# A change to a kernel

A Trainium2 kernel in raw Bass. Each change is traced through the code before it is run; then its result is given, and at the end why.

## The inputs

From the reference program:

~~~python
D_MODEL = 1024
BATCH = 1
SEQ = 256
DEPTH = 2
LRU_WIDTH = D_MODEL // 2
LRU_HEADS = 8
LRU_HEAD_DIM = LRU_WIDTH // LRU_HEADS
CONV_WIDTH = 4
LRU_C = 8.0
RWKV_WIDTH = D_MODEL // 2
RWKV_HEAD_DIM = 64
RWKV_HEADS = RWKV_WIDTH // RWKV_HEAD_DIM
DECAY_LORA = 64
AAA_LORA = 64
GATE_LORA = 128
RWKV_IN = 3 * RWKV_WIDTH + DECAY_LORA + AAA_LORA + GATE_LORA
EVEN_IN = 2 * LRU_WIDTH + RWKV_IN
GN_EPS = 64e-5
DIFF_HEAD_DIM = 64
DIFF_HEADS = D_MODEL // (2 * DIFF_HEAD_DIM)
DIFF_V_DIM = 2 * DIFF_HEAD_DIM
QKV_DIM = 2 * DIFF_HEADS * 2 * DIFF_HEAD_DIM + DIFF_HEADS * DIFF_V_DIM
ROPE_DIM = DIFF_HEAD_DIM // 4
ROPE_THETA = 500000.0
Q_BLOCK = 128
FFN_DIM = 2816
N_EXPERTS = 8
TOP_K = 2
EXPERT_DIM = 3584
RMS_EPS = 1e-6
F32 = jnp.float32
GRID_W = 64
CTX_LEN = 256
QBLK = 128
ROPE_THETA_2 = 10000.0
EPS = 1e-6
POOL_GROUPS = 4
POOL_CH = 64
POOL_DIM = POOL_GROUPS * POOL_CH
POOL_WINDOWS = (2, 4, 8, 16)
HEAD_DIM = 64
GQA_HEADS = 12
GQA_KV_HEADS = 4
MLA_HEADS = 8
MLA_V = 64
def setup_inputs(seed=0):
    out = dict(first_inputs(seed))
    for name, value in second_inputs(seed + 1).items():
        if name != "x":
            out[name + "_2"] = value
    return out
def setup_inputs(seed=0):
    import zlib
    import numpy as np
    out = dict(_drawn_inputs(seed))
    spreads = {}
    factors = {'e_gate_a_b': 8.0,
     'e_gate_x_b': 8.0,
     'e_k_k': 4.963,
     'e_k_a': 2.825,
     'e_gn_w': 3.714,
     'e_gn_b': 3.824,
     'o_k_norm': 3.162,
     'o_lambda_q1': 2.693,
     'o_subln': 3.998,
     'ctx_2': 3.295,
     'l0_ada_b_2': 4.057,
     'l0_norm_mix_2': 5.975,
     'l0_norm_ffn_2': 2.684,
     'l0_pool_scale_2': 5.824,
     'l0_q_gain_2': 8.0,
     'l0_k_gain_2': 8.0,
     'l1_ada_b_2': 4.533,
     'l1_norm_mix_2': 8.0,
     'l1_norm_ffn_2': 2.964,
     'l1_mla_q_a_gain_2': 8.0,
     'l1_mla_kv_a_gain_2': 8.0,
     'l1_mla_w_uq_2': 4.619,
     'l1_mla_q_gain_2': 8.0,
     'l1_mla_k_gain_2': 8.0,
     'l1_na_q_gain_2': 8.0,
     'l1_na_k_gain_2': 8.0,
     'l1_na_rpb_2': 40.765}
    for name, (base, spread) in spreads.items():
        noise = np.random.default_rng([zlib.crc32(name.encode()), seed]).standard_normal(out[name].shape)
        drawn = base * np.exp(spread * noise) if base else spread * noise
        out[name] = jnp.asarray(drawn.astype(out[name].dtype))
    for name, factor in factors.items():
        out[name] = (out[name] * factor).astype(out[name].dtype)
    return out
~~~

## The kernel

This version passes the check below. Parts that the changes do not touch are left out, as marked.

~~~python
import math
import numpy as np
import concourse.bass as bass
from concourse import mybir
from contextlib import ExitStack
P = 128
D = 1024
KD = D // P
T = 256
NT = T // P
F_FFN = 2816
N_EXP = 8
F_EXP = 3584
RING = 4
SLOT = 3 * D
FBLK = 128
NB_FFN = F_FFN // FBLK
NB_EXP = F_EXP // FBLK
# ... lines 19 to 46 left out
G_EXP = NB_EXP // RING
assert FIRST["l0_in"] % RING == 0 and NB_EXP % RING == 0
CAP = P
MAX_VISITS = N_EXP + 3
# ... lines 51 to 75 left out
def program(nc, x_in, ctx_in, pos_in, pack_in, const_in, band_in, bias_in, stream_in, out):
# ... lines 77 to 83 left out
    MUL, ADD, SUB, MAX, MIN = ALU.mult, ALU.add, ALU.subtract, ALU.max, ALU.min
    ctx = ExitStack()
    with ctx:
# ... lines 87 to 103 left out
        psum = ctx.enter_context(nc.psum_tensor("psum", [P, 8, 512], f32))
        sems = {}
        def sem(name):
            if name not in sems:
                sems[name] = ctx.enter_context(nc.semaphore(name))
            return sems[name]
        w_ready = [sem(f"w_ready{r}") for r in range(RING)]
        w_used = [sem(f"w_used{r}") for r in range(RING)]
        e_ready = [sem(f"expert_ready{r}") for r in range(RING)]
        e_used = [sem(f"expert_used{r}") for r in range(RING)]
# ... lines 114 to 120 left out
        def vec(name, i=0, n=1):
            o = PACK[name][0] + i
            return pack[:, o:o + n]
# ... lines 124 to 126 left out
        def cst(name):
            o, n = CONST[name]
            return const[:, o:o + n]
        ident = cst("ident")
# ... lines 131 to 137 left out
        O_XN, O_HT, O_W = 0, 2048, 6144
        xn = ar(O_XN, 2048, "p (j d) -> p j d", j=NT)
        hT = ar(O_HT, 4096, "p (k t) -> p k t", k=KD)
        counts = {}
        def step(eng, ins, name):
            ins.then_inc(sem(name), 1)
            counts[name] = counts.get(name, 0) + 1
            eng.wait_ge(sem(name), counts[name])
        def slot_ready(pe, n):
            pe.wait_ge(w_ready[n % RING], 16 * (n // RING + 1))
        def slot_used(eng, n):
            eng.wait_ge(w_used[n % RING], n // RING + 1)
# ... lines 150 to 172 left out
        def norm_dve(dve, k, src, gain, shift, off, meanwhile=None):
            for j in range(NT):
                step(dve, dve.tensor_tensor_reduce(xn[:, j, :], src[:, j, :], src[:, j, :], 1.0, 0.0, MUL, ADD,
                                                   ss[:, j:j + 1]), "dve_step")
            rstd = inverse_root_dve(dve, ss, D)
            dve.tensor_scalar(xn[:, 0, :], src[:, 0, :], rstd[:, 0:1], None, MUL)
            step(dve, dve.tensor_scalar(xn[:, 1, :], src[:, 1, :], rstd[:, 1:2], None, MUL), "norm_xn")
            if meanwhile:
                meanwhile()
            for c in range(KD):
# ... lines 183 to 187 left out
                if c == KD // 2 - 1:
                    ins.then_inc(sem("norm_half"), 1)
            step(dve, ins, "norm_hT")
        def norm_pe(pe, k):
            pe.wait_ge(sem("norm_xn"), k + 1)
            for c in range(KD):
                for j in range(NT):
                    ins = pe.transpose(psum[:, c // 2, (c % 2) * T + j * P:(c % 2) * T + j * P + P],
                                       xn[:, j, c * P:(c + 1) * P], ident)
# ... lines 197 to 202 left out
        x_hi, x_lo = [parts(o, 2048, "p (k t) -> p k t", k=KD) for o in (0, 27648)]
        def blocks(name, n, bank, o, ready, used, hi, lo):
# ... lines 205 to 207 left out
            return {"name": name, "n": n, "bank": bank, "ready": ready, "used": used, "x_hi": hi, "x_lo": lo,
                    "silu": pair(o), "h": pair(o + 2 * n), "h_hi": h_hi, "h_lo": h_lo}
        def place(ph, t0, b0, i, it):
            return (ph + i) % RING, it + (t0 + (ph + i) // RING), it * RING + (b0 + i)
        def turns(nb):
            return (nb - 4) // RING, 2 + (nb - 4) // RING * RING
        def gate_up_pe(pe, f, at, i):
            r, turn, blk = at
            s, n, b = f["name"], f["n"], i % 2
            pe.wait_ge(sem(s + "_w_lo"), blk + 1)
            if i >= 2:
                pe.wait_ge(sem(s + "_h"), blk - 1)
            for part in range(2):
                for k in range(KD):
# ... lines 222 to 226 left out
                    ins = pe.matmul(dst, lo, f["x_hi"][:, k, :], start=False, stop=(k == KD - 1))
            ins.then_inc(sem(s + "_gu"), 1)
        def down_pe(pe, f, at, i, first, last):
            r, turn, blk = at
            s, b, tiles = f["name"], i % 2, f["n"] // P
            pe.wait_ge(sem(s + "_h"), blk + 1)
            pe.wait_ge(f["used"][r], turn + 1)
            for j in range(tiles):
                for hf in range(2):
                    dst = psum[:, f["bank"] - 2 * tiles + 2 * j + hf, :]
# ... lines 237 to 240 left out
                    ins = pe.matmul(dst, h_lo, hi, start=False, stop=last)
            ins.then_inc(sem(s + "_dn"), 1)
        def blocks_pe(pe, f, ph, t0, b0, nb, spread):
            def gu(i, it=0):
                gate_up_pe(pe, f, place(ph, t0, b0, i, it), i)
            def dn(i, it=0):
                down_pe(pe, f, place(ph, t0, b0, i, it), i, i == 0, i == nb - 1)
            loops, tail = turns(nb)
            gu(0)
            gu(1)
            dn(0)
            if spread:
                spread()
            with pe.Fori(0, loops) as it:
                for u in range(RING):
                    gu(2 + u, it)
                    dn(1 + u, it)
            for i in range(tail, nb):
                gu(i)
                dn(i - 1)
            dn(nb - 1)
        def split_act(act, f, at, i):
            r, turn, blk = at
            act.wait_ge(f["ready"][r], turn * 16 + 16)
# ... lines 265 to 272 stand in the diff
            s, b = f["name"], i % 2
            act.wait_ge(sem(s + "_gu"), blk + 1)
            if i >= 2:
                act.wait_ge(sem(s + "_h"), blk - 1)
            act.activation(f["silu"][:, b, :], psum[:, f["bank"] + b, 0:f["n"]], ACT.Silu).then_inc(sem(s + "_silu"), 1)
        def blocks_act(act, f, ph, t0, b0, nb):
            def at(i, it=0):
                return place(ph, t0, b0, i, it)
            def stage(i, it=0):
                silu_act(act, f, at(i, it), i)
                if i + 2 < nb:
                    split_act(act, f, at(i + 2, it), i + 2)
            loops, tail = turns(nb)
            stage(0)
            stage(1)
            with act.Fori(0, loops) as it:
                for u in range(RING):
                    stage(2 + u, it)
            for i in range(tail, nb):
                stage(i)
        def split_dve(dve, f, at, i):
            r, turn, blk = at
            for part in range(3):
                o = part * D
                hi, lo = [w[:, i % 2, o:o + D] if part < 2 else d[:, i % 4, :] for w, d in ((w_hi, d_hi), (w_lo, d_lo))]
                dve.wait_ge(sem(f["name"] + "_w_hi"), blk * 3 + (part + 1))
                ins = dve.tensor_tensor(lo, slot_of[r][:, o:o + D], hi.bitcast(f32), SUB)
                if part == 1:
                    ins.then_inc(sem(f["name"] + "_w_lo"), 1)
            ins.then_inc(f["used"][r], 1)
        def hidden_dve(dve, f, at, i):
            r, turn, blk = at
            s, n, b = f["name"], f["n"], i % 2
            dve.wait_ge(sem(s + "_silu"), blk + 1)
# ... lines 307 to 309 left out
            dve.wait_ge(sem(s + "_h_hi"), blk + 1)
            dve.tensor_tensor(f["h_lo"][:, b, :], f["h"][:, b, :], f["h_hi"][:, b, :].bitcast(f32), SUB)\
               .then_inc(sem(s + "_h"), 1)
        def blocks_dve(dve, f, ph, t0, b0, nb, spread):
            def at(i, it=0):
                return place(ph, t0, b0, i, it)
            def stage(i, it=0):
                hidden_dve(dve, f, at(i, it), i)
                if i + 2 < nb:
                    split_dve(dve, f, at(i + 2, it), i + 2)
            loops, tail = turns(nb)
            stage(0)
            stage(1)
            if spread:
                spread()
            with dve.Fori(0, loops) as it:
                for u in range(RING):
                    stage(2 + u, it)
            for i in range(tail, nb):
                stage(i)
        swiglu = blocks("ffn", T, 4, O_W, w_ready, w_used, x_hi, x_lo)
        def ffn_at(name, q, i):
            return place(FIRST[name] % RING, FIRST[name] // RING, q * NB_FFN, i, 0)
# ... lines 333 to 336 left out
        def ffn_act(act, k, q, name):
            n0 = FIRST[name]
            split_act(act, swiglu, ffn_at(name, q, 0), 0)
            act.wait_ge(sem("norm_tr"), 4 * k + 4)
            for half, ready in ((slice(0, 4), "norm_half"), (slice(4, 8), "norm_hT")):
                act.wait_ge(sem(ready), k + 1)
                act.activation(x_hi[:, half, :], hT[:, half, 0:T], ACT.Copy).then_inc(sem("x_hi"), 1)
            split_act(act, swiglu, ffn_at(name, q, 1), 1)
            blocks_act(act, swiglu, n0 % RING, n0 // RING, q * NB_FFN, NB_FFN)
        def ffn_norm_dve(dve, k, q, name, src, gain, shift, also=None):
            def ahead():
                split_dve(dve, swiglu, ffn_at(name, q, 0), 0)
                if also:
                    also()
            norm_dve(dve, k, src, gain, shift, 0, ahead)
        def ffn_dve(dve, q, name, spread=None):
            n0 = FIRST[name]
            for half in range(2):
                ks = slice(4 * half, 4 * half + 4)
                dve.wait_ge(sem("x_hi"), 2 * q + half + 1)
                ins = dve.tensor_tensor(x_lo[:, ks, :], hT[:, ks, 0:T], x_hi[:, ks, :].bitcast(f32), SUB)
            ins.then_inc(sem("x_lo"), 1)
            split_dve(dve, swiglu, ffn_at(name, q, 1), 1)
            blocks_dve(dve, swiglu, n0 % RING, n0 // RING, q * NB_FFN, NB_FFN, spread)
            dve.wait_ge(sem("ffn_dn"), (q + 1) * NB_FFN)
        def add_tokens(dve, dst, scale_row=None, tmp=None):
            for j in range(NT):
                src = psum[:, 2 * j:2 * j + 2, :].rearrange("p b n -> p (b n)")
                if scale_row is not None:
# ... lines 366 to 368 left out
        def out_proj_pe(pe, n0, lhs, tiles):
            for s in range(3):
                slot_ready(pe, n0 + s)
                w = slot_of[(n0 + s) % RING]
                for k in range(3 * s, min(3 * s + 3, KD)):
                    for j in range(tiles):
                        for hf in range(2):
                            o = (k - 3 * s) * D + hf * 512
                            ins = pe.matmul(psum[:, 2 * j + hf, :], lhs[:, k, j * P:(j + 1) * P], w[:, o:o + 512],
                                            start=(k == 0), stop=(k == KD - 1))
                ins.then_inc(w_used[(n0 + s) % RING], 1)
        ADA_0 = [0, 2, 4, 7, 10, 11, ADA_SLOTS - ADA_LATE, ADA_SLOTS]
        cond_z = ar(25600, KD * 254, "p (k n) -> p k n", k=KD)
        ada_rows = ar(27648, P)
        def ada_act(act):
            act.wait_ge(sem("pack_in"), 32)
            act.activation(scT, vec("cond", 0, 16), ACT.Silu).then_inc(sem("ada_silu"), 1)
        def ada_z_dve(dve):
            step(dve, dve.memset(cond_z, 0.0), "dve_step")
            step(dve, dve.tensor_copy(cond_z[:, :, 126:128], scT.rearrange("p (k n) -> p k n", k=KD)), "ada_z")
# ... lines 389 to 391 left out
        def ada_pe(pe, l, s0, s1):
# ... lines 393 to 396 left out
            for s in range(s0, s1):
# ... lines 398 to 400 left out
                for c in range(3 * s, 3 * s + 3):
                    for k in range(KD):
                        o = k * COLS + (c - 3 * s) * P
                        ins = pe.matmul(psum[:, 6 + l, 0:P], cond_z[:, k, 126 - 2 * c:254 - 2 * c], w[:, o:o + P],
                                        start=(c in starts and k == 0), stop=(c + 1 in ends and k == KD - 1))
                ins.then_inc(w_used[n % RING], 1)
        def ada_rows_act(act, l, slots=ADA_SLOTS):
            slot_used(act, ada_slot(l, slots - 1))
            act.activation(ada_rows, psum[:, 6 + l, 0:P], ACT.Copy).then_inc(sem("ada_rows"), 1)
# ... lines 410 to 413 left out
        def ada_tr_pe(pe, l):
            pe.wait_ge(sem("ada_rows"), l + 2)
            pe.transpose(psum[:, 6 + l, P:2 * P], ada_rows, ident).then_inc(sem("ada_tr"), 1)
        def ada_mods_dve(dve, l):
            dve.wait_ge(sem("ada_tr"), l + 1)
            b = vec(f"l{l}_ada_b_2", 0, 48).unsqueeze(2).to_broadcast([P, 48, 2])
# ... lines 420 to 474 left out
            def S(ins, name="dve_step"):
                step(dve, ins, name)
# ... lines 477 to 496 left out
            def S(ins, name="dve_step"):
                step(dve, ins, name)
# ... lines 499 to 533 left out
        def lru_act(act):
# ... lines 535 to 546 left out
            act.activation(u2, u1, ACT.Sigmoid, scale=2.0 * math.sqrt(2.0 / math.pi)).then_inc(sem("lru_act"), 1)
        def rwkv_in_dve(dve):
            def S(ins, name="dve_step"):
                step(dve, ins, name)
# ... lines 551 to 587 left out
        def rwkv_in_act(act):
# ... lines 589 to 604 left out
            act.activation(t4, t4, ACT.Exp, scale=-1.0).then_inc(sem("rw_exps"), 1)
# ... lines 606 to 708 left out
        def rwkv_tile_act(act, j):
# ... lines 710 to 715 left out
            for l in range(1, 6):
                for g in range(2):
                    act.wait_ge(sem("inv_y"), (6 * j + l) * 2 + g + 1)
                    act.activation(Yb[:, 4 * g:4 * g + 4, :], psum[:, 4 * g, :].rearrange("p (h t) -> p h t", h=4),
                                   ACT.Copy).then_inc(sem("inv_yc"), 1)
            act.wait_ge(sem("rw_gv"), j + 1)
            act.activation(GVb, psum[:, 3, :], ACT.Copy).then_inc(sem("rw_gvev"), 1)
            act.wait_ge(sem("rw_uw"), j + 1)
            act.activation(WTb, psum[:, 0, :].rearrange("p (c t) -> p c t", c=4), ACT.Copy)
            act.activation(Ub, psum[:, 7, :], ACT.Copy).then_inc(sem("rw_uwev"), 1)
        def rwkv_tile_dve(dve, j):
            def S(ins, name="dve_step"):
                step(dve, ins, name)
# ... lines 729 to 785 left out
            def S(ins, name="dve_step"):
                step(dve, ins, name)
# ... lines 788 to 814 left out
        def piece_act(act, f, i):
# ... lines 816 to 823 left out
            act.activation(hi, src, ACT.Copy).then_inc(sem("piece_hi"), 1)
        def piece_dve(dve, f, i):
            src, hi, lo = piece(f, i)
            dve.wait_ge(sem("piece_hi"), f["piece0"] + i + 1)
            dve.tensor_tensor(lo, src, hi.bitcast(f32), SUB).then_inc(sem("piece_lo"), 1)
# ... lines 829 to 900 left out
        junk = sm("junk", 64)
# ... lines 902 to 906 left out
        def diff_cols_dve(dve):
            def S(ins, name="dve_step"):
                step(dve, ins, name)
            S(dve.tensor_copy(posf, pos_i[:, :]))
            for j in range(NT):
                S(dve.tensor_scalar(rp_a[:, 8 * j:8 * j + 8], cst("freq"), posf[:, j:j + 1], None, MUL))
# ... lines 913 to 930 left out
            S(dve.tensor_tensor(nlam, lam2[:, 1:2], lam2[:, 0:1], SUB))
# ... lines 932 to 937 left out
        def diff_dve(dve):
            def S(ins, name="dve_step"):
                step(dve, ins, name)
            for half in range(2):
                ks = slice(4 * half, 4 * half + 4)
                dve.wait_ge(sem("px_hi"), half + 1)
                dve.tensor_tensor(x_lo[:, ks, :], hT[:, ks, 0:T], x_hi[:, ks, :].bitcast(f32), SUB)\
# ... lines 945 to 948 left out
            for s in range(N_QKV):
                for i in next_pieces(qkv_split, s):
                    piece_dve(dve, qkv_split, i)
                if s in (2, 3, 5, 6):
# ... lines 953 to 960 left out
                    if j:
                        dve.sem_inc(sem("df_rope"), 1)
            dve.wait_ge(sem("heads_tr"), 2)
            S(dve.tensor_copy(dKT, psum[:, 4:8, :].rearrange("p b (c t) -> p (b c) t", c=2)), "k_fm")
            for n in range(4):
# ... lines 966 to 969 left out
                mask = cst("causal").unsqueeze(1).to_broadcast([P, 8, P])
# ... lines 971 to 984 left out
            dve.sem_inc(sem("df_on"), 1)
# ... lines 986 to 990 left out
        def diff_act(act):
            act.wait_ge(sem("norm_tr"), 12)
            for half, ready in ((slice(0, 4), "norm_half"), (slice(4, 8), "norm_hT")):
                act.wait_ge(sem(ready), 3)
                act.activation(x_hi[:, half, :], hT[:, half, 0:T], ACT.Copy).then_inc(sem("px_hi"), 1)
# ... lines 996 to 998 left out
            act.activation(dQT, psum[:, 0:4, :].rearrange("p b (c t) -> p (b c) t", c=2), ACT.Copy)\
               .then_inc(sem("q_fm"), 1)
            for n in range(4):
# ... lines 1002 to 1010 left out
                act.activation(dAT[:, :, 0:nb, :], src[:, :, 0:nb, :], ACT.Copy).then_inc(sem("df_tev"), 1)
            root_act(act, 16)
            ada_rows_act(act, 1)
        def diff_pe(pe):
            split_proj_pe(pe, qkv_split)
            for part in range(2):
                pe.wait_ge(sem("df_rope"), part + 1)
                pe.wait_ge(sem("qkv_ev"), N_QKV - 1 + part)
                for c in range(8):
                    for j in range(NT):
                        at = (c % 2) * T + j * P
                        ins = pe.transpose(psum[:, 4 * part + c // 2, at:at + P],
                                           qkv[:, j, part * D + c * P:part * D + (c + 1) * P], ident)
# ... lines 1024 to 1026 left out
            for n in range(4):
# ... lines 1028 to 1040 left out
                for hl in range(4):
                    for b in range(j + 1):
                        at = (hl % 2) * T + b * P
                        ins = pe.transpose(psum[:, 4 + hl // 2, at:at + P], dA[:, hl, b * P:(b + 1) * P], ident)
# ... lines 1045 to 1054 left out
            for c in range(8):
                for j in range(NT):
                    at = (c % 2) * T + j * P
                    ins = pe.transpose(psum[:, c // 2, at:at + P], dO[:, j, c * P:(c + 1) * P], ident)
# ... lines 1059 to 1063 left out
        top = sm("top", 16)
        topf = sm("topf", 4)
        gts = sm("gts", 4)
        oneh = sm("oneh", 8)
        over, rank = sm("over", 8), sm("rank", 8)
        topi = sb("topi", 16, u32)
        plan_i = ar(9888, 16).bitcast(i32)
        plan_f = sm("plan_f", 16)
        xe = ar(6144, KD * CAP, "p (k s) -> p k s", k=KD)
        pick = ar(7168, NT * CAP, "p (j s) -> p j s", j=NT)
        give = ar(7424, NT * CAP, "p (j s) -> p j s", j=NT)
        giveT = ar(7680, NT * CAP, "p (j t) -> p j t", j=NT)
        oute = ar(7936, D)
        before = ar(8960, P)
        NV = MAX_VISITS + 1
# ... lines 1079 to 1085 stand in the diff
        pick_tmp = ar(9872, 16)
        def moe_count(eng):
            eng.wait_ge(sem("moe_plan"), 1)
            return eng.value_load(plan_i[0:1, 0:1], min_val=N_EXP, max_val=MAX_VISITS)
        def moe_gather_pe(pe, v):
            pe.wait_ge(sem("moe_pick"), v + 1)
            for half in range(2):
                for c in range(4):
                    k = 4 * half + c
                    for j in range(NT):
# ... lines 1096 to 1106 stand in the diff
                hi, lo = [w[:, b, 0:2 * D].rearrange("p (g c n) -> p g c n", g=2, c=KD)[:, :, k, :] for w in (w_hi, w_lo)]
# ... lines 1108 to 1116 stand in the diff
            pe.transpose(psum[:, 6 + i % 2, 2 * P:3 * P], e_h[:, i % 2, :], ident).then_inc(sem("moe_tr"), 1)
        def moe_down_pe(pe, at, i):
            r, turn, blk = at
            b = i % 2
            pe.wait_ge(sem("moe_h"), blk + 1)
            pe.wait_ge(e_used[r], turn + 1)
            for hf in range(2):
                dst = psum[:, 4 + hf, :]
                hi, lo = [d[:, i % 4, hf * 512:(hf + 1) * 512] for d in (d_hi, d_lo)]
                pe.matmul(dst, eh_hi[:, b, :], hi, start=(i == 0), stop=False)
                pe.matmul(dst, eh_hi[:, b, :], lo, start=False, stop=False)
                ins = pe.matmul(dst, eh_lo[:, b, :], hi, start=False, stop=(i == NB_EXP - 1))
            ins.then_inc(sem("moe_dn"), 1)
        def moe_pe(pe):
            pe.wait_ge(sem("norm_hT"), 4)
            for j in range(NT):
                for k in range(KD):
                    ins = pe.matmul(psum[:, 6, 8 * j:8 * j + 8], hT[:, k, j * P:(j + 1) * P],
                                    mat("router")[:, 8 * k:8 * k + 8], start=(k == 0), stop=(k == KD - 1))
            ins.then_inc(sem("moe_routed"), 1)
            pe.wait_ge(sem("moe_sel"), 1)
            for j in range(NT):
                for hf in range(2):
                    pe.matmul(psum[:, 2 * j + hf, :], giveT[:, 0, :], x_tm[:, j, hf * 512:(hf + 1) * 512],
                              start=True, stop=False)
            pe.matmul(psum[:, 7, 0:8], before, sel[:, :, 0], start=True, stop=True)
            pe.matmul(psum[:, 7, 8:16], cst("ones"), sel[:, :, 0], start=True, stop=False)
            pe.matmul(psum[:, 7, 8:16], before, sel[:, :, 1], start=False, stop=True)
            for j in range(NT):
# ... lines 1146 to 1183 stand in the diff
                                    start=False, stop=True)
            ins.then_inc(sem("moe_sum"), 1)
        def moe_xe_act(act, v):
            act.wait_ge(sem("moe_gather"), 2 * v + 2)
            for dst in (xe, xe_hi):
                for c in range(4, 8):
                    ins = act.activation(dst[:, c, :], psum[:, 7, (c - 4) * CAP:(c - 3) * CAP], ACT.Copy,
                                         scale=vec("o_ln_ffn", c))
            ins.then_inc(sem("moe_xe_hi"), 1)
        def moe_silu_act(act, at, i):
            r, turn, blk = at
            act.wait_ge(sem("moe_gu"), blk + 1)
            act.activation(e_silu[:, i % 2, :], psum[:, 6 + i % 2, 0:FBLK], ACT.Silu).then_inc(sem("moe_silu"), 1)
        def moe_hi_act(act, at, i):
            r, turn, blk = at
            act.wait_ge(sem("moe_tr"), blk + 1)
            act.activation(eh_hi[:, i % 2, :], psum[:, 6 + i % 2, 2 * P:3 * P], ACT.Copy).then_inc(sem("moe_h_hi"), 1)
        def moe_act(act):
# ... lines 1202 to 1230 stand in the diff
                dve.tensor_scalar(give[:, j, :], cst("iota"), vpos[:, at], vwgt[:, at], ALU.is_equal, MUL)
                ins = dve.tensor_scalar(pick[:, j, :], cst("iota"), vpos[:, at], vsel[:, at], ALU.is_equal, MUL)
            ins.then_inc(sem("moe_pick"), 1)
        def moe_xe_dve(dve, v):
            dve.wait_ge(sem("moe_gather"), 2 * v + 1)
            gain = vec("o_ln_ffn", 0, 4).unsqueeze(2).to_broadcast([P, 4, CAP])
            for dst in (xe, xe_hi):
                ins = dve.tensor_tensor(dst[:, 0:4, :], psum[:, 6, :].rearrange("p (c s) -> p c s", c=4), gain, MUL)
            ins.then_inc(sem("moe_xe_own"), 1)
            dve.wait_ge(sem("moe_xe_own"), v + 1)
            dve.wait_ge(sem("moe_xe_hi"), v + 1)
            dve.tensor_tensor(xe_lo, xe, xe_hi.bitcast(f32), SUB).then_inc(sem("moe_xe"), 1)
        def moe_hidden_dve(dve, at, i):
# ... lines 1244 to 1251 stand in the diff
            b = i % 2
            dve.wait_ge(sem("moe_h_hi"), blk + 1)
            dve.tensor_tensor(eh_lo[:, b, :], psum[:, 6 + b, 2 * P:3 * P], eh_hi[:, b, :].bitcast(f32), SUB)\
               .then_inc(sem("moe_h"), 1)
        def moe_plan_dve(dve):
            def S(ins, name="dve_step"):
                step(dve, ins, name)
            iota8 = cst("iota")[:, 0:N_EXP]
            S(dve.tensor_scalar(before, cst("causal"), 0.0, None, ALU.is_lt))
            S(dve.memset(giveT[:, 0, :], 0.0))
            dve.wait_ge(sem("moe_routed"), 1)
            S(dve.tensor_copy(logit, psum[:, 6, 0:16]))
            for j in range(NT):
                S(dve.max(top[:, 8 * j:8 * j + 8], logit[:, 8 * j:8 * j + 8]))
                S(dve.max_index(topi[:, 8 * j:8 * j + 8], top[:, 8 * j:8 * j + 8], logit[:, 8 * j:8 * j + 8]))
                S(dve.tensor_copy(topf[:, 2 * j:2 * j + 2], topi[:, 8 * j:8 * j + 2]))
                S(dve.tensor_tensor(gts[:, 2 + j:3 + j], top[:, 8 * j + 1:8 * j + 2], top[:, 8 * j:8 * j + 1], SUB),
# ... lines 1269 to 1287 left out
            for e in range(1, N_EXP):
                S(dve.tensor_tensor(rank[:, e:e + 1], rank[:, e - 1:e], over[:, e - 1:e], ADD))
            S(dve.tensor_tensor(plan_f[:, 0:1], rank[:, 7:8], over[:, 7:8], ADD))
            S(dve.tensor_scalar(plan_f[:, 0:1], plan_f[:, 0:1], float(N_EXP), None, ADD))
            for dst, src in ((vsel, sel), (vpos, pos), (vwgt, wgt)):
                S(dve.memset(dst[:, 2 * N_EXP:2 * NV], 0.0))
                S(dve.tensor_copy(dst[:, 0:2 * N_EXP], src.rearrange("p e j -> p (e j)")))
            S(dve.tensor_copy(plan_f[:, 1:9], iota8))
            for n in range(MAX_VISITS - N_EXP):
                S(dve.scalar_tensor_tensor(oneh, rank, float(n), over, ALU.is_equal, MUL))
                S(dve.tensor_tensor_reduce(pick_tmp[:, 0:8], oneh, iota8, 1.0, 0.0, MUL, ADD,
                                           plan_f[:, 9 + n:10 + n]))
                for dst, src in ((vsel, sel), (vpos, pos), (vwgt, wgt)):
                    for j in range(NT):
                        o = 2 * (N_EXP + n) + j
                        S(dve.tensor_tensor_reduce(pick_tmp[:, 0:8], oneh, src[:, :, j], 1.0, 0.0, MUL, ADD,
                                                   dst[:, o:o + 1]))
            S(dve.tensor_scalar(vpos[:, 2 * N_EXP:2 * MAX_VISITS], vpos[:, 2 * N_EXP:2 * MAX_VISITS], -float(CAP), None,
                                ADD))
            S(dve.tensor_copy(plan_i[:, 0:12], plan_f[:, 0:12]), "moe_plan")
        def moe_dve(dve):
# ... lines 1309 to 1338 stand in the diff
                     "dve_step")
        def spread_dve(dve, q, layer, idx, cond, dst, diag):
            d3 = diag.rearrange("p (c n) -> p c n", c=8)
            for c in range(8):
                ins = dve.tensor_scalar(d3[:, c, :], ident, mod[layer][:, 8 * idx + c, cond:cond + 1], None, MUL)
            step(dve, ins, "spread_diag")
            dve.wait_ge(sem("spread_ps"), q + 1)
            step(dve, dve.tensor_copy(dst, psum[:, 6:8, :].rearrange("p b n -> p (b n)")), "spread_ev")
        def spread_pe(pe, q, diag):
            pe.wait_ge(sem("spread_diag"), q + 1)
            for b in range(2):
                ins = pe.matmul(psum[:, 6 + b, :], cst("ones"), diag[:, 512 * b:512 * b + 512], start=True, stop=True)
            ins.then_inc(sem("spread_ps"), 1)
        at_mx, at_rs, at_rc = sm("at_mx", 4), sm("at_rs", 8), sm("at_rc", 4)
        at_n = {"pe": 0, "act": 0, "dve": 0}
        def attn_pe(pe, rounds, probs, pT):
# ... lines 1355 to 1362 left out
            for n, rd in enumerate(rounds):
# ... lines 1364 to 1369 left out
                for i in range(4):
                    pe.wait_ge(sem("at_norm"), 4 * (r0 + n) + i + 1)
                    for b in range(nb):
                        ins = pe.transpose(psum[:, 4 + i, b * P:(b + 1) * P], probs[:, i, b * P:(b + 1) * P], ident)
# ... lines 1374 to 1382 left out
        def attn_act(act, rounds, probs, pT, scale):
            r0 = at_n["act"]
            at_n["act"] += len(rounds)
            def exps(n):
                rd = rounds[n]
                act.wait_ge(sem("at_max"), r0 + n + 1)
                for i in range(4):
                    src = probs[:, i, 0:rd["keys"]] if rd["bias"] is not None else psum[:, i, 0:rd["keys"]]
                    o = 4 * ((r0 + n) % 2) + i
                    ins = act.activation(probs[:, i, 0:rd["keys"]], src, ACT.Exp, bias=at_mx[:, i:i + 1],
                                         scale=1.0 if rd["bias"] is not None else scale, accum_out=at_rs[:, o:o + 1])
                ins.then_inc(sem("at_exp"), 1)
            exps(0)
            for n, rd in enumerate(rounds):
                nb = rd["keys"] // P
                act.wait_ge(sem("at_t"), r0 + n + 1)
                act.activation(pT[:, 0:2, 0:nb, :], psum[:, 4:6, 0:rd["keys"]].rearrange("p i (b q) -> p i b q", q=P),
                               ACT.Copy).then_inc(sem("at_teva"), 1)
# ... lines 1401 to 1403 left out
                for i in range(4):
                    rows = rd["rows"][i]
                    ins = act.activation(rd["o"][i], psum[rows:rows + 64, 4, i * P:(i + 1) * P], ACT.Copy)
                ins.then_inc(sem("at_o"), 1)
        def attn_dve(dve, rounds, probs, pT, scale):
            r0 = at_n["dve"]
            at_n["dve"] += len(rounds)
            def S(ins, name="dve_step"):
                step(dve, ins, name)
            def maxima(n):
# ... lines 1414 to 1416 left out
                if rd["bias"] is not None:
                    dve.tensor_scalar(probs[:, :, T:2 * T], src[:, :, T:2 * T], scale, None, MUL)
                    S(dve.scalar_tensor_tensor(probs[:, :, 0:T], src[:, :, 0:T], scale, rd["bias"], MUL, ADD))
                    src = probs[:, :, 0:rd["keys"]]
                S(dve.tensor_reduce(at_mx, src, AX.X, MAX))
                S(dve.tensor_scalar(at_mx, at_mx, -1.0 if rd["bias"] is not None else -scale, None, MUL), "at_max")
# ... lines 1423 to 1431 left out
            for n, rd in enumerate(rounds):
                nb = rd["keys"] // P
                ahead = n + 1 < len(rounds) and rounds[n + 1]["bias"] is None
                if ahead:
# ... lines 1436 to 1439 left out
                if n + 1 < len(rounds):
                    if not ahead:
# ... lines 1442 to 1474 left out
        def l0_pe(pe):
            n0 = FIRST["l0_in"]
            pe.wait_ge(sem("norm_hT"), 6)
            for j in range(4):
                if j >= 2:
                    pe.wait_ge(sem("l0_ev"), j - 1)
                for s in range(4):
# ... lines 1482 to 1484 left out
                    for k in range(KD):
# ... lines 1486 to 1522 left out
        def l0_act(act):
# ... lines 1524 to 1535 left out
            act.activation(dT.rearrange("p m c t -> p m (c t)"), psum[:, 0:2, :], ACT.Copy).then_inc(sem("pool_dev"), 1)
            act.wait_ge(sem("heads_tr"), 3)
            act.activation(gQT, psum[:, 0:6, :], ACT.Copy).then_inc(sem("q_fm"), 1)
            attn_act(act, l0_rounds(), g_probs, g_pT, 0.125)
        def l0_dve(dve):
            def S(ins, name="dve_step"):
                step(dve, ins, name)
            for j in range(4):
# ... lines 1544 to 1551 left out
                dve.sem_inc(sem("l0_heads"), 1)
# ... lines 1553 to 1608 left out
        def l1_x_act(act, cond):
            act.wait_ge(sem("norm_hT"), 9 + cond)
            act.activation(l1_x[cond][0], hT[:, :, T * cond:T * cond + T], ACT.Copy).then_inc(sem("px_hi"), 1)
# ... lines 1612 to 1702 left out
        def l1_act(act):
# ... lines 1704 to 1719 left out
            act.activation(mkT[0:96], psum[0:96, :, :], ACT.Copy).then_inc(sem("l1_heads_fm"), 1)
# ... lines 1721 to 1725 left out
            act.activation(nkT[64:128, 1::2, :], psum[64:128, 2:6, :], ACT.Copy).then_inc(sem("l1_nkT"), 1)
            attn_act(act, na_rounds(), m_probs, m_pT, 0.125)
        def l1_dve(dve):
            def S(ins, name="dve_step"):
                step(dve, ins, name)
# ... lines 1731 to 1739 left out
            for s in range(len(W_L1) - 1):
# ... lines 1741 to 1747 left out
                elif s == 3:
                    low(C_CKV, 256, 4)
                    dve.sem_inc(sem("l1_low"), 1)
# ... lines 1751 to 1766 left out
            dve.sem_inc(sem("l1_mq"), 1)
# ... lines 1768 to 1775 left out
            dve.sem_inc(sem("l1_mk"), 1)
# ... lines 1777 to 1786 left out
        def _(sp):
# ... lines 1788 to 1799 left out
            for r in range(RING):
                sp.wait_ge(w_used[r], G_MOE)
                sp.dma_start(slot_of[r], stream_in[MOE_SLOT0 + r]).then_inc(e_ready[r], 16)
            with sp.Fori(1, (N_EXP - 1) * G_EXP) as g:
                for r in range(RING):
                    sp.wait_ge(e_used[r], g)
                    sp.dma_start(slot_of[r], stream_in[g * RING + (MOE_SLOT0 + r)]).then_inc(e_ready[r], 16)
            n_visits = moe_count(sp)
            with sp.Fori(N_EXP - 1, n_visits) as v:
                expert = sp.value_load(plan_i[0:1, bass.ds(v + 1, 1)], min_val=0, max_val=N_EXP - 1)
                with sp.Fori(0, G_EXP) as g:
                    for r in range(RING):
                        sp.wait_ge(e_used[r], v * G_EXP + g)
                        sp.dma_start(slot_of[r], stream_in[expert * NB_EXP + g * RING + (MOE_SLOT0 + r)])\
                          .then_inc(e_ready[r], 16)
            for r in range(RING):
                sp.wait_ge(e_used[r], n_visits * G_EXP)
# ... lines 1817 to 1858 left out
        def _(act):
# ... lines 1860 to 1862 left out
            act.activation(lexp, lz, ACT.Exp, scale=-1.0).then_inc(sem("lru_act"), 1)
# ... lines 1864 to 1891 left out
        def _(dve):
# ... lines 1893 to 1926 left out
            dve.sem_inc(sem("x_final"), 1)
# ... lines 1928 to 1991 left out
        at = 0
# ... lines 1993 to 2065 left out
~~~

## The check

Each version is built for the chip and then run in the instruction-level simulator with its race detector on. The run must end, and the outputs must be finite and agree with the reference within bounds. A version can fail by a data race, a semaphore race, a deadlock, NaN or inf, wrong values, a read of memory that it has not written, or a refusal by the build. The simulator fills memory that was never written with NaN and refuses most reads of bytes that still belong to an earlier tile. The race detector takes semaphore waits and drains, with what follows from them, as order. Queue order serves between TensorE's matmuls and transposes, except in the row-tile case below; on another engine it does not order a compute instruction's write after an earlier compute instruction's read, whatever the distance. It also counts as data races, when nothing orders them, two engines on one PSUM bank and 32-partition quadrant, reads included; two matmuls from different row tiles of one tiling mode into one bank and quadrant; and two Pool instructions in which different Q7 cores both read or both write the same 16 partitions, the cores being counted from each operand's start partition. A wait on an engine's compute instruction covers its earlier compute instructions. Most reads of SBUF or PSUM bytes last written under another tensor's name are refused, padding included.

## Change 1, to the kernel above

~~~diff
--- before.py
+++ after.py
@@ -265,8 +265,8 @@
             for part in range(2):
                 act.activation(w_hi[:, i % 2, part * D:part * D + D], slot_of[r][:, part * D:part * D + D], ACT.Copy)\
                    .then_inc(sem(f["name"] + "_w_hi"), 1)
-            if i >= 4:
-                act.wait_ge(sem(f["name"] + "_dn"), blk - 3)
+            if i >= 4 or f.get("ahead"):
+                act.wait_ge(sem(f["name"] + "_dn"), blk - 3 + f.get("ahead", 0))
             act.activation(d_hi[:, i % 4, :], slot_of[r][:, 2 * D:3 * D], ACT.Copy).then_inc(sem(f["name"] + "_w_hi"), 1)
         def silu_act(act, f, at, i):
             r, turn, blk = at
@@ -1079,7 +1079,9 @@
         sel, pos, wgt = [ar(9088 + 16 * i, 16, "p (e j) -> p e j", j=NT) for i in range(3)]
         vsel, vpos, vwgt = [ar(9152 + 2 * NV * i, 2 * NV) for i in range(3)]
         xe_hi, xe_lo = [parts(27648 + D * i, D, "p (k s) -> p k s", k=KD) for i in range(2)]
-        experts = {"name": "moe", "ready": e_ready, "used": e_used}
+        AHEAD = 4
+        GATHER_AT = 8
+        experts = {"name": "moe", "ready": e_ready, "used": e_used, "ahead": AHEAD}
         e_silu, e_h = [ar(10240 + 2 * CAP * i, 2 * CAP, "p (b t) -> p b t", b=2) for i in range(2)]
         eh_hi, eh_lo = [parts(10752 + 2 * CAP * i, 2 * CAP, "p (b t) -> p b t", b=2) for i in range(2)]
         tot = ar(9856, 8)
@@ -1096,11 +1098,11 @@
                         ins = pe.matmul(psum[:, 6 + half, c * CAP:(c + 1) * CAP], xn[:, j, k * P:(k + 1) * P],
                                         pick[:, j, :], start=(j == 0), stop=(j == NT - 1))
                 ins.then_inc(sem("moe_gather"), 1)
-        def moe_gate_up_pe(pe, at, i):
+        def moe_gate_up_pe(pe, at, i, wait_h=True):
             r, turn, blk = at
             b = i % 2
             pe.wait_ge(sem("moe_w_lo"), blk + 1)
-            if i >= 2:
+            if wait_h:
                 pe.wait_ge(sem("moe_h"), blk - 1)
             dst = psum[:, 6 + b, 0:2 * FBLK].rearrange("p (g n) -> p g n", g=2)
             for k in range(KD):
@@ -1108,9 +1110,14 @@
                 pe.matmul(dst, xe_hi[:, k, :], hi, start=(k == 0), stop=False)
                 pe.matmul(dst, xe_hi[:, k, :], lo, start=False, stop=False)
                 ins = pe.matmul(dst, xe_lo[:, k, :], hi, start=False, stop=(k == KD - 1))
-            if i < NT:
-                ins = pe.transpose(psum[:, 6 + b, 3 * P:4 * P], give[:, i, :], ident)
+            if i in (2, 3):
+                ins = pe.transpose(psum[:, 6 + b, 3 * P:4 * P], give[:, i - 2, :], ident)
             ins.then_inc(sem("moe_gu"), 1)
+        def moe_gather_chunk_pe(pe, i, k):
+            for j in range(NT):
+                ins = pe.matmul(psum[:, 6 + i % 2, 3 * P:4 * P], xn[:, j, k * P:(k + 1) * P], pick[:, j, :],
+                                start=(j == 0), stop=(j == NT - 1))
+            ins.then_inc(sem("moe_chunk"), 1)
         def moe_transpose_pe(pe, at, i):
             r, turn, blk = at
             pe.wait_ge(sem("moe_h32"), blk + 1)
@@ -1146,38 +1153,47 @@
                 ins = pe.matmul(psum[:, 7, 16:24], cst("ones"), sel[:, :, j], start=(j == 0), stop=(j == NT - 1))
             ins.then_inc(sem("moe_routed"), 1)
             n_visits = moe_count(pe)
+            pe.sem_inc(sem("moe_dn"), AHEAD)
             moe_gather_pe(pe, 0)
-            with pe.Fori(0, n_visits) as v:
-                def gu(i, it=0):
-                    moe_gate_up_pe(pe, place(0, v * G_EXP, v * NB_EXP, i, it), i)
-                def tr(i, it=0):
-                    moe_transpose_pe(pe, place(0, v * G_EXP, v * NB_EXP, i, it), i)
-                def dn(i, it=0):
-                    moe_down_pe(pe, place(0, v * G_EXP, v * NB_EXP, i, it), i)
-                pe.wait_ge(sem("moe_xe"), v + 1)
-                gu(0)
-                gu(1)
-                tr(0)
-                gu(2)
-                tr(1)
-                dn(0)
-                with pe.Fori(0, G_EXP - 1) as it:
+            pe.wait_ge(sem("moe_xe"), 1)
+            for i in range(2):
+                moe_gate_up_pe(pe, place(0, 0, 0, i, 0), i, False)
+            def visit(v, more):
+                def at(i, it=0):
+                    return place(0, v * G_EXP, v * NB_EXP, i, it)
+                def step_pe(i, it=0):
+                    moe_gate_up_pe(pe, at(i + 1, it), i + 1)
+                    k = i + 1 - GATHER_AT
+                    if more and isinstance(it, int) and 0 <= k < KD:
+                        if k == 0:
+                            pe.wait_ge(sem("moe_pick"), v + 2)
+                        moe_gather_chunk_pe(pe, i + 1, k)
+                    moe_transpose_pe(pe, at(i, it), i)
+                    moe_down_pe(pe, at(i - 1, it), i - 1)
+                moe_transpose_pe(pe, at(0), 0)
+                for i in range(1, 15):
+                    step_pe(i)
+                with pe.Fori(0, 3) as it:
                     for u in range(RING):
-                        gu(3 + u, it)
-                        tr(2 + u, it)
-                        dn(1 + u, it)
-                gu(NB_EXP - 1)
-                for i in range(NB_EXP - 3, NB_EXP):
-                    if i + 1 < NB_EXP:
-                        tr(i + 1)
-                    dn(i)
-                moe_gather_pe(pe, v + 1)
+                        step_pe(15 + u, it)
+                last = NB_EXP - 1
+                moe_transpose_pe(pe, at(last), last)
+                moe_down_pe(pe, at(last - 1), last - 1)
+                moe_down_pe(pe, at(last), last)
+                if more:
+                    pe.wait_ge(sem("moe_xe"), v + 2)
+                    moe_gate_up_pe(pe, at(NB_EXP), NB_EXP)
                 pe.wait_ge(sem("moe_out_act"), v + 1)
                 pe.wait_ge(sem("moe_out_dve"), v + 1)
                 for j in range(NT):
                     for hf in range(2):
                         pe.matmul(psum[:, 2 * j + hf, :], giveT[:, j, :], oute[:, hf * 512:(hf + 1) * 512],
                                   start=False, stop=False)
+                if more:
+                    moe_gate_up_pe(pe, at(NB_EXP + 1), NB_EXP + 1)
+            with pe.Fori(0, n_visits - 1) as v:
+                visit(v, True)
+            visit(n_visits - 1, False)
             for j in range(NT):
                 for hf in range(2):
                     ins = pe.matmul(psum[:, 2 * j + hf, :], ident, x_tm[:, j, hf * 512:(hf + 1) * 512],
@@ -1202,29 +1218,40 @@
             act.wait_ge(sem("moe_top"), 1)
             act.activation(gts[:, 0:2], gts[:, 2:4], ACT.Exp).then_inc(sem("moe_exp"), 1)
             n_visits = moe_count(act)
-            with act.Fori(0, n_visits) as v:
+            split_act(act, experts, place(0, 0, 0, 0, 0), 0)
+            moe_xe_act(act, 0)
+            split_act(act, experts, place(0, 0, 0, 1, 0), 1)
+            def visit(v, more):
                 def at(i, it=0):
                     return place(0, v * G_EXP, v * NB_EXP, i, it)
                 def stage(i, it=0):
-                    if i < NB_EXP:
-                        moe_silu_act(act, at(i, it), i)
+                    moe_silu_act(act, at(i, it), i)
+                    k = i - 1 - GATHER_AT
+                    if more and isinstance(it, int) and 0 <= k < KD:
+                        act.wait_ge(sem("moe_chunk"), v * KD + (k + 1))
+                        act.activation(xe[:, k, :], psum[:, 6 + (i - 1) % 2, 3 * P:4 * P], ACT.Copy,
+                                       scale=vec("o_ln_ffn", k))
                     if i:
                         moe_hi_act(act, at(i - 1, it), i - 1)
-                    if i + 2 < NB_EXP:
+                    if i + 2 < NB_EXP or more and i + 2 == NB_EXP:
                         split_act(act, experts, at(i + 2, it), i + 2)
-                split_act(act, experts, at(0), 0)
-                moe_xe_act(act, v)
-                split_act(act, experts, at(1), 1)
-                loops, tail = turns(NB_EXP)
-                stage(0)
-                stage(1)
-                with act.Fori(0, loops) as it:
+                for i in range(18):
+                    stage(i)
+                with act.Fori(0, 2) as it:
                     for u in range(RING):
-                        stage(2 + u, it)
-                for i in range(tail, NB_EXP + 1):
+                        stage(18 + u, it)
+                for i in range(26, NB_EXP):
                     stage(i)
-                act.wait_ge(sem("moe_dn"), v * NB_EXP + NB_EXP)
+                if more:
+                    act.activation(xe_hi, xe, ACT.Copy).then_inc(sem("moe_xe_hi"), 1)
+                moe_hi_act(act, at(NB_EXP - 1), NB_EXP - 1)
+                act.wait_ge(sem("moe_dn"), v * NB_EXP + (NB_EXP + AHEAD))
                 act.activation(oute[:, 0:512], psum[:, 4, :], ACT.Copy).then_inc(sem("moe_out_act"), 1)
+                if more:
+                    split_act(act, experts, at(NB_EXP + 1), NB_EXP + 1)
+            with act.Fori(0, n_visits - 1) as v:
+                visit(v, True)
+            visit(n_visits - 1, False)
         def moe_pick_dve(dve, v):
             for j in range(NT):
                 at = bass.ds(v * NT + j, 1) if not isinstance(v, int) else slice(v * NT + j, v * NT + j + 1)
@@ -1244,8 +1271,8 @@
             r, turn, blk = at
             b = i % 2
             dve.wait_ge(sem("moe_silu"), blk + 1)
-            if i < NT:
-                dve.tensor_copy(giveT[:, i, :], psum[:, 6 + b, 3 * P:4 * P])
+            if i in (2, 3):
+                dve.tensor_copy(giveT[:, i - 2, :], psum[:, 6 + b, 3 * P:4 * P])
             dve.tensor_tensor(e_h[:, b, :], e_silu[:, b, :], psum[:, 6 + b, FBLK:2 * FBLK], MUL).then_inc(sem("moe_h32"), 1)
         def moe_lo_dve(dve, at, i):
             r, turn, blk = at
@@ -1309,30 +1336,38 @@
             moe_plan_dve(dve)
             n_visits = moe_count(dve)
             moe_pick_dve(dve, 0)
-            with dve.Fori(0, n_visits) as v:
+            split_dve(dve, experts, place(0, 0, 0, 0, 0), 0)
+            moe_xe_dve(dve, 0)
+            split_dve(dve, experts, place(0, 0, 0, 1, 0), 1)
+            def visit(v, more):
                 def at(i, it=0):
                     return place(0, v * G_EXP, v * NB_EXP, i, it)
                 def stage(i, it=0):
-                    if i < NB_EXP:
-                        moe_hidden_dve(dve, at(i, it), i)
+                    moe_hidden_dve(dve, at(i, it), i)
                     if i:
                         moe_lo_dve(dve, at(i - 1, it), i - 1)
-                    if i + 2 < NB_EXP:
+                    if i + 2 < NB_EXP or more and i + 2 == NB_EXP:
                         split_dve(dve, experts, at(i + 2, it), i + 2)
-                split_dve(dve, experts, at(0), 0)
-                moe_xe_dve(dve, v)
-                split_dve(dve, experts, at(1), 1)
-                loops, tail = turns(NB_EXP)
-                stage(0)
-                stage(1)
-                moe_pick_dve(dve, v + 1)
-                with dve.Fori(0, loops) as it:
+                for i in range(18):
+                    stage(i)
+                    if i == 3 and more:
+                        moe_pick_dve(dve, v + 1)
+                with dve.Fori(0, 2) as it:
                     for u in range(RING):
-                        stage(2 + u, it)
-                for i in range(tail, NB_EXP + 1):
+                        stage(18 + u, it)
+                for i in range(26, NB_EXP):
                     stage(i)
-                dve.wait_ge(sem("moe_dn"), v * NB_EXP + NB_EXP)
+                if more:
+                    dve.wait_ge(sem("moe_xe_hi"), v + 2)
+                    dve.tensor_tensor(xe_lo, xe, xe_hi.bitcast(f32), SUB).then_inc(sem("moe_xe"), 1)
+                moe_lo_dve(dve, at(NB_EXP - 1), NB_EXP - 1)
+                dve.wait_ge(sem("moe_dn"), v * NB_EXP + (NB_EXP + AHEAD))
                 dve.tensor_copy(oute[:, 512:1024], psum[:, 5, :]).then_inc(sem("moe_out_dve"), 1)
+                if more:
+                    split_dve(dve, experts, at(NB_EXP + 1), NB_EXP + 1)
+            with dve.Fori(0, n_visits - 1) as v:
+                visit(v, True)
+            visit(n_visits - 1, False)
             dve.wait_ge(sem("moe_sum"), 1)
             for j in range(NT):
                 step(dve, dve.tensor_copy(x_tm[:, j, :], psum[:, 2 * j:2 * j + 2, :].rearrange("p b n -> p (b n)")),
~~~

### Trace

1. Hunks in order.
   - `split_act`: the `_dn` wait now also runs for i < 4 when "ahead" is set, with threshold blk-3+ahead.
   - Names: AHEAD=4, GATHER_AT=8.
   - `moe_gate_up_pe`: flag `wait_h`; the `give` transposes move from i=0,1 to i=2,3, still in bank 6+b, columns 384:512.
   - New `moe_gather_chunk_pe`: two matmuls into bank 6+i%2, columns 384:512, semaphore moe_chunk.
   - PE: moe_dn starts at 4; blocks 0 and 1 of the next visit are issued at the end of this one; the last visit is peeled off.
   - ACT: copies chunks into xe, later xe to xe_hi; splits blocks 28 and 29 ahead.
   - DVE: `giveT` copy at i=2,3; pick for v+1 after stage 3; xe_lo near the end; the same splits ahead.

2. Does the moe_dn offset hold? `pe.sem_inc(sem("moe_dn"), AHEAD)` gives 4, and down of block b brings it to 4+b+1. Block B reuses d_hi slot B%4 from block B-4, whose down yields 4+(B-4)+1 = B+1. The wait is blk-3+4 = B+1. Block 0 waits for 1 and block 3 for 4, both met by the starting 4; block 28 waits for 29, that is, down 24. The `oute` wait is 28v+32 = 4+28(v+1). FFN blocks have no "ahead" key, so their numbers stay. The count agrees.

3. Do the loop ranges cover each block once? NB_EXP=28 and G_EXP=7.
   - PE: blocks 0 and 1 come first. `step_pe(1..14)`, then 15+u over 3 trips gives 15 to 26, so gate-ups are 2 to 27, transposes 0 to 26 and downs 0 to 25. The tail does transpose 27 and downs 26 and 27.
   - ACT and DVE: stages 0 to 17, 18 to 25 in 2 trips, then 26 and 27, with `moe_hi`/`moe_lo` of 27 after.
   - Splits: stage i splits i+2 up to 27, stage 26 splits 28, and 29 follows `oute`.
   - `place` for i=28 gives r=0, turn 7v+7, blk 28v+28, exactly the next visit's block 0; 28 is even and a multiple of 4, so the double-buffer parities continue.

4. Can the pre-issued blocks hang? gate-up 28 waits for moe_w_lo 29, supplied by DVE stage 26, for moe_h 27, supplied by `moe_lo_dve(26)` in stage 27, and for moe_xe v+2. That needs moe_xe_hi v+2: one increment from `moe_xe_act(0)` and one per earlier visit, then the new copy after stage 27. ACT stage 27 needs gate-up 27, which PE issued in step 26. gate-up 29 waits for moe_h 28 and for a split placed after `oute` on both engines; PE meanwhile waits only for `moe_out_act` and `moe_out_dve`, which precede that split. No cycle.

5. xe_hi and xe_lo are rewritten after stage 27. `moe_silu_act(27)` waited for moe_gu of gate-up 27, the last PE reader of the old values, and DVE follows through moe_xe_hi. Closed.

6. `give` and `giveT`: the DVE pick for v+1 comes after `moe_hidden_dve(3)`, which follows moe_silu 4, hence moe_gu 4, whose increment sits on the second `give` transpose. `pick` was last read by the previous visit's chunks (in visit 0 by `moe_gather_pe(pe, 0)`), earlier on PE. giveT at i=2 is written after gate-up 2, which PE issues behind the previous visit's `giveT` matmuls (in visit 0 behind those ahead of the visits). These orders hold.

7. Banks 6 and 7 with the chunk. Take visit 0, more, i=7 on PE: `moe_gate_up_pe(... 8)` fills bank 6, and its last matmul carries `ins.then_inc(sem("moe_gu"), 1)`, bringing moe_gu to 9. PE then waits for moe_pick 2, which DVE posts after stage 3, and issues `moe_gather_chunk_pe(pe, 8, 0)`: two matmuls over 128 partitions into bank 6, columns 384:512.
   ACT's stage 8 runs `act.wait_ge(sem("moe_gu"), blk + 1)`, that is 9, and reads `psum[:, 6 + i % 2, 0:FBLK]`, bank 6.
   Is there any order between that read and the chunk? The semaphore fires on the gate-up matmul, before the chunk; ACT waits on moe_chunk only in stage 9. PE waits on neither moe_silu nor moe_h32 for block 8 before the chunk. Thus a TensorE write and a ScalarE read meet in one bank, all four quadrants, unordered. Disjoint columns do not help: the Trainium skill's PSUM page says collisions go by bank and quadrant, reads included. The old `give` transpose was ahead of the moe_gu increment, so it lacked this exposure.

8. Could PE queue order or timing close it? The chunk follows gate-up 8 directly on PE with pick already available, and silu 8 is released by gate-up 8. They tend to overlap, and no wait exists for the detector to credit. DVE's `e_silu` multiply reading bank 6 after moe_silu is equally unordered with the chunk.

9. The ACT chunk copy in stage 9: silu 9 waits for gate-up 9 (moe_gu 10), then `moe_chunk` 1, then ACT reads bank 6 columns 384:512. DVE's `moe_hidden_dve(8)` reads bank 6 with only moe_silu 9 behind it, so the two reads are unordered. PE's transpose 8 writes bank 6 after moe_h32 9 alone, so it too is unordered with the ACT copy; `moe_hi_act(8)`, which waits on moe_tr, comes after that copy. Two further conflicts of the same kind.

10. Remaining places. `xe` chunk writes and the later xe_hi copy are both on ACT with no semaphore of their own between them, but many ACT instructions and waits stand between; nothing is decided there. The initial gather to banks 6 and 7 is followed by gate-up 0 only after `moe_xe` 1, which follows both engines' reads. The starting `sem_inc` and later moe_dn increments all come from PE. No operand in the new copies is illegal: ACT and DVE access PSUM, and the matmul outputs are 128 columns.

11. n_visits is at least 8, so the `more` visits always run and the chunks always occur. Offsets, counts and liveness hold; the missing order is between chunk matmuls and the silu read in the same bank, first at block 8 of visit 0. The conflicts of step 9 come a little later. The forecast is a data race through a PSUM bank conflict.

Verdict before the run: it fails with a data race (chance of passing: 5 in 100).

### Result

The version failed with a data race.

~~~text
PsumBankConflict: PSUM bank conflict (core 0): Activation READ(psum) and the earlier PE WRITE(psum) both use PSUM bank 6, partitions 0-31, and nothing orders them: the earlier instruction is PE instruction #3798 and engine Activation is only synchronized with PE instructions through #3796.
Prior Instruction I-3693 :  PE Matmult out=[dt.float32@psum_set+3456:[[4096, 128], [1, 128]]] in=[dt.float32@arena_set+7296:[[29805, 128], [1, 128]], dt.float32@arena_set+1024:[[29805, 128], [1, 128]]] start_tensor_calc=False stop_tensor_calc=True tile_size=(128, 128) tile_position=(0, 0)  update:S[moe_chunk]++1
Current Instruction I-9414 : ACT Activation wait:S[moe_gu]>=R[Activation_tmp_9398] out=[dt.float32@arena_set+10240:[[29805, 128], [1, 128]]] in=[dt.float32@psum_set+3072:[[4096, 128], [1, 128]], 0, 1, 0] func=ActivationFunctionType.Silu  update:S[moe_silu]++1
~~~

## Why change 1 failed

Another version passed the same check. Against the failing version (the hunks that bear on the fault; 5 others are left out):

~~~diff
--- before.py
+++ after.py
@@ -1086,6 +1086,11 @@
         eh_hi, eh_lo = [parts(10752 + 2 * CAP * i, 2 * CAP, "p (b t) -> p b t", b=2) for i in range(2)]
         tot = ar(9856, 8)
         pick_tmp = ar(9872, 16)
+        def chunk_at(i):
+            return i - GATHER_AT if 0 <= i - GATHER_AT < KD else None
+        def moe_more(eng):
+            eng.wait_ge(sem("moe_plan"), 1)
+            return eng.value_load(plan_i[0:1, 12:13], min_val=N_EXP - 1, max_val=MAX_VISITS - 1)
         def moe_count(eng):
             eng.wait_ge(sem("moe_plan"), 1)
             return eng.value_load(plan_i[0:1, 0:1], min_val=N_EXP, max_val=MAX_VISITS)
@@ -1098,7 +1103,7 @@
                         ins = pe.matmul(psum[:, 6 + half, c * CAP:(c + 1) * CAP], xn[:, j, k * P:(k + 1) * P],
                                         pick[:, j, :], start=(j == 0), stop=(j == NT - 1))
                 ins.then_inc(sem("moe_gather"), 1)
-        def moe_gate_up_pe(pe, at, i, wait_h=True):
+        def moe_gate_up_pe(pe, at, i, wait_h=True, chunk=None):
             r, turn, blk = at
             b = i % 2
             pe.wait_ge(sem("moe_w_lo"), blk + 1)
@@ -1112,12 +1117,11 @@
                 ins = pe.matmul(dst, xe_lo[:, k, :], hi, start=False, stop=(k == KD - 1))
             if i in (2, 3):
                 ins = pe.transpose(psum[:, 6 + b, 3 * P:4 * P], give[:, i - 2, :], ident)
+            elif chunk is not None:
+                for j in range(NT):
+                    ins = pe.matmul(psum[:, 6 + b, 3 * P:4 * P], xn[:, j, chunk * P:(chunk + 1) * P], pick[:, j, :],
+                                    start=(j == 0), stop=(j == NT - 1))
             ins.then_inc(sem("moe_gu"), 1)
-        def moe_gather_chunk_pe(pe, i, k):
-            for j in range(NT):
-                ins = pe.matmul(psum[:, 6 + i % 2, 3 * P:4 * P], xn[:, j, k * P:(k + 1) * P], pick[:, j, :],
-                                start=(j == 0), stop=(j == NT - 1))
-            ins.then_inc(sem("moe_chunk"), 1)
         def moe_transpose_pe(pe, at, i):
             r, turn, blk = at
             pe.wait_ge(sem("moe_h32"), blk + 1)
@@ -1161,18 +1165,15 @@
             def visit(v, more):
                 def at(i, it=0):
                     return place(0, v * G_EXP, v * NB_EXP, i, it)
-                def step_pe(i, it=0):
-                    moe_gate_up_pe(pe, at(i + 1, it), i + 1)
-                    k = i + 1 - GATHER_AT
-                    if more and isinstance(it, int) and 0 <= k < KD:
-                        if k == 0:
-                            pe.wait_ge(sem("moe_pick"), v + 2)
-                        moe_gather_chunk_pe(pe, i + 1, k)
+                def step_pe(i, it=0, chunk=None):
+                    if chunk == 0:
+                        pe.wait_ge(sem("moe_pick"), v + 2)
+                    moe_gate_up_pe(pe, at(i + 1, it), i + 1, True, chunk)
                     moe_transpose_pe(pe, at(i, it), i)
                     moe_down_pe(pe, at(i - 1, it), i - 1)
                 moe_transpose_pe(pe, at(0), 0)
                 for i in range(1, 15):
-                    step_pe(i)
+                    step_pe(i, 0, chunk_at(i + 1) if more else None)
                 with pe.Fori(0, 3) as it:
                     for u in range(RING):
                         step_pe(15 + u, it)
@@ -1217,26 +1218,26 @@
         def moe_act(act):
             act.wait_ge(sem("moe_top"), 1)
             act.activation(gts[:, 0:2], gts[:, 2:4], ACT.Exp).then_inc(sem("moe_exp"), 1)
-            n_visits = moe_count(act)
+            act.activation(junk[:, 0:2], cst("freq")[:, 0:2], ACT.Silu)
+            n_more = moe_more(act)
             split_act(act, experts, place(0, 0, 0, 0, 0), 0)
             moe_xe_act(act, 0)
             split_act(act, experts, place(0, 0, 0, 1, 0), 1)
             def visit(v, more):
                 def at(i, it=0):
                     return place(0, v * G_EXP, v * NB_EXP, i, it)
-                def stage(i, it=0):
+                def stage(i, it=0, chunk=None):
+                    if chunk is not None:
+                        act.wait_ge(sem("moe_gu"), at(i, it)[2] + 1)
+                        act.activation(xe[:, chunk, :], psum[:, 6 + i % 2, 3 * P:4 * P], ACT.Copy,
+                                       scale=vec("o_ln_ffn", chunk))
                     moe_silu_act(act, at(i, it), i)
-                    k = i - 1 - GATHER_AT
-                    if more and isinstance(it, int) and 0 <= k < KD:
-                        act.wait_ge(sem("moe_chunk"), v * KD + (k + 1))
-                        act.activation(xe[:, k, :], psum[:, 6 + (i - 1) % 2, 3 * P:4 * P], ACT.Copy,
-                                       scale=vec("o_ln_ffn", k))
                     if i:
                         moe_hi_act(act, at(i - 1, it), i - 1)
                     if i + 2 < NB_EXP or more and i + 2 == NB_EXP:
                         split_act(act, experts, at(i + 2, it), i + 2)
                 for i in range(18):
-                    stage(i)
+                    stage(i, 0, chunk_at(i) if more else None)
                 with act.Fori(0, 2) as it:
                     for u in range(RING):
                         stage(18 + u, it)
~~~

`moe_gate_up_pe` ends with `ins.then_inc(sem("moe_gu"), 1)`. Only afterwards does `moe_gather_chunk_pe` issue two matmuls into columns 384:512 of the same bank, counted on `moe_chunk`. For block 8, `silu_act`'s counterpart `moe_silu_act` waits for `moe_gu` alone, then reads columns 0:128 of bank 6. ACT first waits for `moe_chunk` in stage 9, so nothing orders chunk and read.

The message fits: 3456 = 6*512 + 384 is the chunk output; inputs 7296 (`pick`, j=1) and 1024 (`xn`, j=1, k=0) make it the second matmul of chunk 0; 3072 and 10240 are bank 6 and `e_silu` half 0. ACT is synchronized through #3796, two short of #3798; that the two are the chunk's own matmuls is likely.

The repair issues the chunk under `elif chunk is not None:` before the `moe_gu` increment, so that wait covers it. ACT's copy moves ahead of `moe_silu_act`. That is a cure, not a silenced check.

The deciding rule, in the message and on the Trainium skill's PSUM page, is that two engines on one bank and quadrant collide even at disjoint columns. A run on the chip would be harmed if they overlap: `PSUM_COLLISION` and, mostly, wrong data in the read.

The trace in hindsight. The forecast was right. Step 7 decided it, naming the pair, bank and block that the message reports.

Step 9 is partly false: "DVE's `moe_hidden_dve(8)` reads bank 6 with only moe_silu 9 behind it, so the two reads are unordered". Gate-up 9 waits for `moe_h` 8, which `moe_lo_dve` of block 7 posts in DVE stage 8, after `moe_hidden_dve` of block 8. ACT's copy follows gate-up 9, so the reads are ordered. "Two further conflicts" is one: transpose 8 against the copy, not run. The passing version lacks it: the copy precedes silu 8, and transpose 8 follows through `moe_h32`.

The DVE conflict with the chunk in step 8 is also real by the code, not run, and gone from the passing version.

To carry over. When a matmul into a PSUM bank is added after the matmul that carries the increment, check every other engine's access to that bank that this increment releases, even at disjoint columns. Before calling a pair unordered, follow the waits through third engines too.
